# SBUF plan of the mixing buffers re-laid under the MoE unit slots, with a separate staging buffer for one late weight half and reordered first-expert unit prefetch

A Trainium2 kernel in raw Bass, reviewed for correctness before it was run.

## The reference

~~~python
import jax, jax.numpy as jnp
from jax import lax
import numpy as np
D_MODEL = 1024
BATCH = 1
SEQ = 256
DEPTH = 2
D_MIX = D_MODEL
D_POOL = D_MIX // 2
POOL_WINDOWS = (2, 4, 8, 16)
N_POOL_GROUPS = len(POOL_WINDOWS)
POOL_GROUP_DIM = D_POOL // N_POOL_GROUPS
D_ATTN = D_MIX - D_POOL
NA_HEAD_DIM = 32
NA_HEADS = D_ATTN // NA_HEAD_DIM
D_IN = D_POOL + 3 * D_ATTN
GRID_W = 64
NA_KH_MAX = 8
NA_KW = 16
D_FF = 4 * D_MODEL
N_EXPERTS = 8
TOP_K = 2
D_FF_EXPERT = (7 * D_MODEL) // 2
MOE_BLOCK = 256
RMS_EPS = 1e-6
N_DENSE = (DEPTH + 1) // 2
N_MOE = DEPTH // 2
kernel_name = 'hybrid_pool_natten_moe_encoder'
def rmsnorm(x, g):
    xf = x.astype(jnp.float32)
    y = xf * lax.rsqrt(jnp.mean(xf * xf, axis=-1, keepdims=True) + RMS_EPS)
    return (y * g.astype(jnp.float32)).astype(x.dtype)
def pool_mixer(u, pool_w, pool_scale):
    S = u.shape[1]
    uf = u.astype(jnp.float32)
    cs = jnp.concatenate([jnp.zeros_like(uf[:, :1]), jnp.cumsum(uf, axis=1)], axis=1)
    t = np.arange(S)
    outs = []
    for g, w in enumerate(POOL_WINDOWS):
        c_lo, c_hi = g * POOL_GROUP_DIM, (g + 1) * POOL_GROUP_DIM
        lo = np.clip(t - w // 2, 0, S)
        hi = np.clip(t + w - w // 2, 0, S)
        csg = cs[:, :, c_lo:c_hi]
        win_mean = (csg[:, hi] - csg[:, lo]) / (hi - lo).astype(np.float32)[None, :, None]
        delta = (win_mean - uf[:, :, c_lo:c_hi]).astype(u.dtype)
        outs.append(jnp.einsum('bsc,cd->bsd', delta, pool_w[g]))
    return jnp.concatenate(outs, axis=-1) * pool_scale
def neighbourhood_attention(q, k, v, rpb):
    B, S = q.shape[0], q.shape[1]
    rows = S // GRID_W
    kh = min(NA_KH_MAX, rows)
    qg = (q * (NA_HEAD_DIM ** -0.5)).reshape(B, rows, GRID_W, NA_HEADS, NA_HEAD_DIM)
    kg = k.reshape(B, rows, GRID_W, NA_HEADS, NA_HEAD_DIM)
    vg = v.reshape(B, rows, GRID_W, NA_HEADS, NA_HEAD_DIM)
    cols = np.arange(GRID_W)
    c0 = np.clip(cols - NA_KW // 2, 0, GRID_W - NA_KW)
    col_idx = c0[:, None] + np.arange(NA_KW)[None, :]
    dc = col_idx - cols[:, None] + (NA_KW - 1)
    def one_row(r):
        r0 = jnp.clip(r - kh // 2, 0, rows - kh)
        k_rows = lax.dynamic_slice_in_dim(kg, r0, kh, axis=1)
        v_rows = lax.dynamic_slice_in_dim(vg, r0, kh, axis=1)
        k_nb = k_rows[:, :, col_idx]
        v_nb = v_rows[:, :, col_idx]
        q_row = lax.dynamic_index_in_dim(qg, r, axis=1, keepdims=False)
        s = jnp.einsum('bchd,bicjhd->bhcij', q_row, k_nb, preferred_element_type=jnp.float32)
        dr = r0 + jnp.arange(kh) - r + (NA_KH_MAX - 1)
        bias = rpb[:, dr[:, None, None], dc[None, :, :]]
        s = s + jnp.transpose(bias, (0, 2, 1, 3)).astype(jnp.float32)[None]
        p = jax.nn.softmax(s.reshape(B, NA_HEADS, GRID_W, kh * NA_KW), axis=-1)
        p = p.reshape(B, NA_HEADS, GRID_W, kh, NA_KW).astype(v.dtype)
        return jnp.einsum('bhcij,bicjhd->bchd', p, v_nb)
    out = lax.map(one_row, jnp.arange(rows))
    return jnp.transpose(out, (1, 0, 2, 3, 4)).reshape(B, S, D_ATTN)
def swiglu(x, wg, wu, wd):
    a = jnp.einsum('bsd,df->bsf', x, wg)
    b = jnp.einsum('bsd,df->bsf', x, wu)
    return jnp.einsum('bsf,fd->bsd', jax.nn.silu(a) * b, wd)
def moe_swiglu(h, w_router, w_gate, w_up, w_down):
    B, S, D = h.shape
    T = B * S
    xt = h.reshape(T, D)
    logits = jnp.einsum('td,de->te', xt, w_router, preferred_element_type=jnp.float32)
    top_logit, top_idx = lax.top_k(logits, TOP_K)
    gates = jax.nn.softmax(top_logit, axis=-1)
    A = T * TOP_K
    e_flat = top_idx.reshape(A)
    g_flat = gates.reshape(A)
    tok_flat = jnp.repeat(jnp.arange(T, dtype=jnp.int32), TOP_K)
    order = jnp.argsort(e_flat)
    e_sorted = e_flat[order]
    counts = jnp.bincount(e_flat, length=N_EXPERTS)
    padded = (counts + MOE_BLOCK - 1) // MOE_BLOCK * MOE_BLOCK
    start = jnp.cumsum(counts) - counts
    pad_end = jnp.cumsum(padded)
    pad_start = pad_end - padded
    dest = pad_start[e_sorted] + (jnp.arange(A) - start[e_sorted])
    n_blocks = (A + MOE_BLOCK - 1) // MOE_BLOCK + N_EXPERTS
    n_rows = n_blocks * MOE_BLOCK
    row_tok = jnp.zeros((n_rows,), jnp.int32).at[dest].set(tok_flat[order])
    row_gate = jnp.zeros((n_rows,), jnp.float32).at[dest].set(g_flat[order])
    block_expert = jnp.minimum(
        jnp.searchsorted(pad_end, jnp.arange(n_blocks) * MOE_BLOCK, side='right'), N_EXPERTS - 1)
    def run_block(args):
        tok, gate, e = args
        xb = xt[tok]
        a = xb @ w_gate[e]
        b = xb @ w_up[e]
        y = (jax.nn.silu(a) * b) @ w_down[e]
        return y * gate[:, None].astype(y.dtype)
    ys = lax.map(run_block, (row_tok.reshape(n_blocks, MOE_BLOCK),
                             row_gate.reshape(n_blocks, MOE_BLOCK), block_expert))
    out = jnp.zeros((T, D), h.dtype).at[row_tok].add(ys.reshape(n_rows, D).astype(h.dtype))
    return out.reshape(B, S, D)
def setup_inputs(seed: int = 0) -> dict:
    key = jax.random.key(seed)
    ks = jax.random.split(key, 17)
    f32 = jnp.float32
    def nrm(k, shape, scale):
        return jax.random.normal(k, shape, f32) * scale
    def gain(k, shape):
        return 1.0 + 0.05 * jax.random.normal(k, shape, f32)
    return {
        'x': nrm(ks[0], (BATCH, SEQ, D_MODEL), 1.0),
        'mix_norm_pre': gain(ks[1], (DEPTH, D_MODEL)),
        'mix_norm_post': gain(ks[2], (DEPTH, D_MODEL)),
        'ffn_norm_pre': gain(ks[3], (DEPTH, D_MODEL)),
        'ffn_norm_post': gain(ks[4], (DEPTH, D_MODEL)),
        'w_in': nrm(ks[5], (DEPTH, D_MODEL, D_IN), D_MODEL ** -0.5),
        'pool_w': nrm(ks[6], (DEPTH, N_POOL_GROUPS, POOL_GROUP_DIM, POOL_GROUP_DIM), POOL_GROUP_DIM ** -0.5),
        'pool_scale': gain(ks[7], (DEPTH, D_POOL)),
        'na_rpb': nrm(ks[8], (DEPTH, NA_HEADS, 2 * NA_KH_MAX - 1, 2 * NA_KW - 1), 0.1),
        'w_out': nrm(ks[9], (DEPTH, D_MIX, D_MODEL), D_MIX ** -0.5),
        'dense_w_gate': nrm(ks[10], (N_DENSE, D_MODEL, D_FF), D_MODEL ** -0.5),
        'dense_w_up': nrm(ks[11], (N_DENSE, D_MODEL, D_FF), D_MODEL ** -0.5),
        'dense_w_down': nrm(ks[12], (N_DENSE, D_FF, D_MODEL), D_FF ** -0.5),
        'moe_router': nrm(ks[13], (N_MOE, D_MODEL, N_EXPERTS), D_MODEL ** -0.5),
        'moe_w_gate': nrm(ks[14], (N_MOE, N_EXPERTS, D_MODEL, D_FF_EXPERT), D_MODEL ** -0.5),
        'moe_w_up': nrm(ks[15], (N_MOE, N_EXPERTS, D_MODEL, D_FF_EXPERT), D_MODEL ** -0.5),
        'moe_w_down': nrm(ks[16], (N_MOE, N_EXPERTS, D_FF_EXPERT, D_MODEL), D_FF_EXPERT ** -0.5),
    }
def reference(x, mix_norm_pre, mix_norm_post, ffn_norm_pre, ffn_norm_post, w_in, pool_w,
              pool_scale, na_rpb, w_out, dense_w_gate, dense_w_up, dense_w_down,
              moe_router, moe_w_gate, moe_w_up, moe_w_down):
    B, S, _ = x.shape
    h = x
    for layer in range(DEPTH):
        hn = rmsnorm(h, mix_norm_pre[layer])
        proj = jnp.einsum('bsd,de->bse', hn, w_in[layer])
        u = proj[..., :D_POOL]
        q = proj[..., D_POOL:D_POOL + D_ATTN].reshape(B, S, NA_HEADS, NA_HEAD_DIM)
        k = proj[..., D_POOL + D_ATTN:D_POOL + 2 * D_ATTN].reshape(B, S, NA_HEADS, NA_HEAD_DIM)
        v = proj[..., D_POOL + 2 * D_ATTN:].reshape(B, S, NA_HEADS, NA_HEAD_DIM)
        y_pool = pool_mixer(u, pool_w[layer], pool_scale[layer])
        y_na = neighbourhood_attention(q, k, v, na_rpb[layer])
        mix = jnp.einsum('bse,ed->bsd', jnp.concatenate([y_pool, y_na], axis=-1), w_out[layer])
        h = h + rmsnorm(mix, mix_norm_post[layer])
        hn = rmsnorm(h, ffn_norm_pre[layer])
        j = layer // 2
        if layer % 2 == 0:
            f = swiglu(hn, dense_w_gate[j], dense_w_up[j], dense_w_down[j])
        else:
            f = moe_swiglu(hn, moe_router[j], moe_w_gate[j], moe_w_up[j], moe_w_down[j])
        h = h + rmsnorm(f, ffn_norm_post[layer])
    return h
_drawn_inputs = setup_inputs
def setup_inputs(seed=0):
    import zlib
    import numpy as np
    out = dict(_drawn_inputs(seed))
    spreads = {}
    factors = {}
    for name, (base, spread) in spreads.items():
        noise = np.random.default_rng([zlib.crc32(name.encode()), seed]).standard_normal(out[name].shape)
        drawn = base * np.exp(spread * noise) if base else spread * noise
        out[name] = __import__('jax').numpy.asarray(drawn.astype(out[name].dtype))
    for name, factor in factors.items():
        out[name] = (out[name] * factor).astype(out[name].dtype)
    return out
~~~

## The kernel before

This version passed the check below.

Parts that the change does not touch are left out, as marked.

~~~python
from contextlib import ExitStack
import concourse.bass as bass
from concourse import mybir
from concourse.alu_op_type import AluOpType as ALU
ACT = mybir.ActivationFunctionType
AX = mybir.AxisListType
F32 = mybir.dt.float32
F32R = mybir.dt.float32r
I32 = mybir.dt.int32
P = 128
D = 1024
DT = D // P
S = 256
NT = S // P
DEPTH = 2
C4 = 512
C2 = 256
HEADS = 16
HD = 32
ROWS, COLS = 4, 64
QC = 32
WIN = 40
WIN0 = 24
KWIN = 16
RPB_H, RPB_R = 15 * 31, 31
SEEN = 3 * RPB_R + (WIN - 1) + 8 + 1
WORDS = -(-4 * 4 * SEEN // 32) * 32
RW = 3 * RPB_H + SEEN
MASKED = -1e30
EPS = 1e-6
POOL_PAD = 8
FE = 3584
DBLOCKS = 4096 // C4
NE = 8
CAP = 96
PAIR = 64
ITEM_CAP = (PAIR, CAP, CAP, PAIR, CAP, PAIR, CAP, PAIR)
ITEM_RANK = (0, 1, 2, 5, 3, 6, 4, 7)
EXTRA = 5
ITEMS = NE + EXTRA
FH = FE // 2
FJ = FH // 4
DJ = D // 4
FT = FH // P
Q = 32
TG = CAP // Q
GROUPS = 8
RING = 3
STAGE = 3
MIX_LOADS = 6
DENSE_LOADS = 3 * DBLOCKS
MOE0 = 2 * MIX_LOADS + DENSE_LOADS
EARLY_UNITS = (8, 16)
SHIFT = 64
UNIT = FE
SLOTS = 12
H_SLOT = 11
EXTRA_SLOTS = 8
def ffn_order(blocks):
    order = [("gate", 0), ("up", 0)]
    for b in range(1, blocks):
        order += [("gate", b), ("down", b - 1), ("up", b)]
    return order + [("down", blocks - 1)]
DENSE = ffn_order(DBLOCKS)
FILL_ENGINE = (0, 1, 0, 0, 0, 1, 0, 1)
FILLS = (FILL_ENGINE.count(0), FILL_ENGINE.count(1))
UNITS = 3 * DT
EXTRA_TURNS = UNITS // EXTRA_SLOTS
HALF_UNITS = DT // 2
BANKS = 2 * TG
PARTS = BANKS - 1
N_UNITS = NE * UNITS
LAST_CUT = UNIT - D
SLOT_OF = [n % SLOTS for n in range(N_UNITS - 1)] + [0]
assert N_UNITS % SLOTS == 0 and H_SLOT not in SLOT_OF[N_UNITS - SLOTS + H_SLOT:]
LOADS = [SLOT_OF[:n].count(SLOT_OF[n]) + 1 for n in range(N_UNITS)]
TAKEN = [max([m for m in range(n) if SLOT_OF[m] == SLOT_OF[n]], default=-1) for n in range(N_UNITS)]
assert UNITS % EXTRA_SLOTS == 0 and HALF_UNITS * UNIT == FT * D
K_ID, K_TRI, K_ONE = 0, P, 2 * P
K_IOTA = 3 * P
K_MASK = K_IOTA + P
K_EDGE = K_MASK + 2 * WIN
K_LT = K_EDGE + 64
K_KEY = K_LT + 64
K_RANK = K_KEY + NE
K_EID = K_RANK + NE
K_CAP = K_EID + NE
K_ZERO = K_CAP + NE
K_EPS = K_ZERO + 2
K_SUM = K_EPS + 1
K_ALL = K_SUM + NE
def mixing_first_load(layer):
    return layer * (MIX_LOADS + DENSE_LOADS)
def hybrid_encoder(nc, x, mix_pre, mix_post, ffn_pre, ffn_post, w_in, pool_w, pool_scale, rpb,
                   w_out, d_gate, d_up, d_down, router, e_gate, e_up, e_down, consts, out):
    with ExitStack() as ctx:
        def sem(name):
            return ctx.enter_context(nc.semaphore(name))
        plan_top = [-(-nc.sbuf_base // 32) * 32]
        def sb(name, shape, dt=F32, over=None, skip=0):
            size = 4
            for n in shape[1:]:
                size *= n
            if over is None:
                at = plan_top[0]
                plan_top[0] += -(-size // 32) * 32
            else:
                at = addr[over] + skip
            addr[name] = at
            return nc.alloc_sbuf_tensor_at(name, shape, dt, offset=at)
        addr = {}
        early = sb("early", [P, len(EARLY_UNITS) * UNIT])
        bias = sb("bias", [P, HEADS * 2 * ROWS * WIN])
        qT = sb("qT", [P, 4, S])
        kT = sb("kT", [P, 4, S])
        sb("shift", [P, SHIFT // 4])
        ring = [sb("ring0", [P, 8 * C4])]
        vv = sb("vv", [P, NT, C4])
        ring += [sb(f"ring{k}", [P, 8 * C4]) for k in range(1, RING)]
        ring_lo = [sb(f"ring_lo{k}", [P, 8 * C4], F32R, over=f"ring{k}") for k in range(RING)]
        w_hi = sb("w_hi", [P, STAGE, 8 * C2], F32R)
        prob_b = sb("prob_b", [P, 2, 4, ROWS, COLS])
        uT = sb("uT", [P, 4, S + 2 * POOL_PAD])
        win_a = sb("win_a", [P, S + 2 * POOL_PAD])
        pt23 = sb("pt23", [P, 2, D])
        sb("gap", [P, (addr["early"] + 4 * UNIT * H_SLOT - plan_top[0]) // 4])
        h = sb("h", [P, NT, D])
        gpost = sb("gpost", [P, D])
        router_sb = sb("router_sb", [P, DT, Q])
        rows = sb("rows", [8, P])
        cols = sb("cols", [P, 8])
        sb("spare", [P, (addr["early"] + 4 * UNIT * SLOTS - plan_top[0]) // 4])
        hs = sb("hs", [P, NT, D])
        hT_hi = sb("hT_hi", [P, DT, S], F32R)
        hT_lo = sb("hT_lo", [P, DT, S], F32R)
        gpre = sb("gpre", [P, D])
        cst = sb("cst", [P, K_ALL])
        st = sb("st", [P, 64])
        prob = sb("prob", [P, 2, 4, ROWS, COLS])
        poolw = sb("poolw", [P, 4, P])
        ypT_lo = sb("ypT_lo", [P, 4, S], F32R)
        delta = sb("delta", [P, 4, S])
        negmax = sb("negmax", [P, 2, 4])
        sums = sb("sums", [P, 2, 4])
        rinv = sb("rinv", [P, 2, 4])
        rt = sb("rt", [P, 512])
        item_pos = sb("item_pos", [P, NT, ITEMS + 1])
        item_gate = sb("item_gate", [P, NT, ITEMS + 1])
        cur = sb("cur", [P, 3, NT])
        plan = sb("plan", [1, 8], I32)
        order = sb("order", [1, 8], I32)
        assert plan_top[0] <= nc.sbuf_usable_end
        win_b = sb("win_b", [P, S + 2 * POOL_PAD], over="rt")
        pt01 = sb("pt01", [P, 2, D], over="hs")
        assert max(4 * RW, 3 * WORDS) <= 4 * 2 * D
        rwords = [sb("rwords_a", [P, RW], over="pt23"), sb("rwords_b", [P, RW], over="ypT_lo")]
        words0 = [sb(f"words0_{k}", [P, 4 * SEEN], over="pt23", skip=WORDS * k) for k in range(3)]
        words0.append(sb("words0_3", [P, 4 * SEEN], over="ypT_lo"))
        junk = sb("junk", [P, NT, D], over="hT_lo")
        win_c = sb("win_c", [P, S + 2 * POOL_PAD], over="ypT_lo")
        win_d = sb("win_d", [P, S + 2 * POOL_PAD], over="ypT_lo", skip=2048)
        hT_full = sb("hT_full", [P, DT, S], over="hT_hi")
        lgT = sb("lgT", [P, S], over="poolw", skip=4 * (DT * CAP + TG * DJ))
        ypT_hi = sb("ypT_hi", [P, 4, S], F32R, over="hT_hi", skip=SHIFT)
        yaT_hi = sb("yaT_hi", [P, 4, S], F32R, over="hT_lo", skip=SHIFT)
        yaT_lo = sb("yaT_lo", [P, 4, S], F32R, over="hT_hi", skip=4 * 4 * S + SHIFT)
        dhid_hi = sb("dhid_hi", [P, 4, S], F32R, over="qT", skip=SHIFT)
        dhid_lo = sb("dhid_lo", [P, 4, S], F32R, over="kT", skip=SHIFT)
        dsilu = sb("dsilu", [P, 2, C4], over="vv")
        facc = sb("facc", [P, NT, D], over="prob")
        hid = sb("hid", [P, 2, TG, FJ], over="hT_hi")
        e = hid[:, :, :, :].rearrange("p h s (t r) -> p h s t r", r=Q)
        hidp = sb("hidp", [P, 2, FT, Q], over="hT_hi", skip=4 * 2 * TG * FJ)
        xT = sb("xT", [P, TG, DT, Q], over="poolw")
        y = sb("y", [P, TG, DJ], over="poolw", skip=4 * DT * CAP)
        pickw = sb("pickw", [P, NT, TG * P], over="poolw", skip=4 * (DT * CAP + TG * DJ))
        pick = sb("pick", [P, NT, CAP], over="poolw", skip=4 * (DT * CAP + TG * DJ + NT * TG * P))
        spread = sb("spread", [P, NT, TG, P], over="gpre")
        units = [sb(f"unit{k}", [P, UNIT], over="early", skip=4 * UNIT * k) for k in range(SLOTS)]
        ident = cst[:, K_ID:K_ID + P]
        tri = cst[:, K_TRI:K_TRI + P]
# ... lines 182 to 189 left out
        edge = cst[:, K_EDGE:K_EDGE + 64].rearrange("p (g s e) -> p g s e", g=4, s=2)
        before = cst[:, K_LT:K_LT + 64].rearrange("p (e f) -> p e f", e=NE)
        biasv = bias[:, :].rearrange("p (h b i j) -> p h b i j", h=HEADS, b=2, i=ROWS)
        def query_order(ap):
            v = ap.rearrange("p (r b c) -> p r b c", b=2, r=ROWS)
            a = [list(d) for d in v.ap]
            return bass.AP(v.tensor, v.offset + QC - 1, a[:-1] + [[-1, QC]])
        def token_order(ap):
            v = ap.rearrange("p (n c) -> p n c", c=QC)
            a = [list(d) for d in v.ap]
            return bass.AP(v.tensor, v.offset + QC - 1, a[:-1] + [[-1, QC]])
        def heads_out(part):
            b, m0, m1 = ((0, 0, 4), (1, 0, 2), (1, 2, 4))[part]
            views = [a[:, m0:m1, :].rearrange("p e (r c) -> p (e r) c", r=ROWS)[:, :, QC * b:QC * (b + 1)]
                     for a in (yaT_hi, yaT_lo)]
            return views + [token_order(pd[:, b * C4 + m0 * P:b * C4 + m1 * P])]
        def probs(g):
            return (prob, prob_b)[g // 4][:, g % 2]
        def pt(k):
            t = pt01 if k < 2 else pt23
            return t[:, k % 2, :].rearrange("p (k m q) -> p k m q", k=2, m=4)
        def columns_half(ap, c):
            return ap.rearrange("p (t n) -> p t n", t=DT)[:, :, c * C2:(c + 1) * C2]
        def half_of(a, c, by_rows):
            if by_rows:
                return a[:, c * 8 * C2:(c + 1) * 8 * C2].rearrange("p (t n) -> p t n", t=2)
            return columns_half(a, c)
        def halves(n):
            seq, c = n // 2, n % 2
            by_rows = rows_first(seq)
            hi = w_hi[:, n % STAGE, :].rearrange("p (t n) -> p t n", t=2 if by_rows else DT)
            return half_of(ring[seq % RING], c, by_rows), hi, half_of(ring_lo[seq % RING], c, by_rows)
        def rows_first(seq):
            j = seq % (MIX_LOADS + DENSE_LOADS)
            return 4 <= j < MIX_LOADS or (j >= MIX_LOADS and DENSE[j - MIX_LOADS][0] == "down")
        psum = ctx.enter_context(nc.psum_tensor("psum", [P, 8 * C4], F32))
        pa, pb, pc, pd = (psum[:, 2 * C4 * n:2 * C4 * (n + 1)] for n in range(4))
        half_landed = [sem(f"half_landed{i}") for i in range(2)]
        w_landed = [sem(f"w_landed{i}") for i in range(RING)]
        unit_landed = [sem(f"unit_landed{i}") for i in range(SLOTS)]
        unit_done = sem("unit_done")
        hi_ready = sem("hi_ready")
        first_hi = sem("first_hi")
        split_ready = sem("split_ready")
        half_done = sem("half_done")
        cst_landed = sem("cst_landed")
        ident_landed = sem("ident_landed")
        x_landed = sem("x_landed")
        rows_landed = sem("rows_landed")
        poolw_landed = sem("poolw_landed")
        gpre0_landed = sem("gpre0_landed")
        gpre_landed = sem("gpre_landed")
        gpost_landed = sem("gpost_landed")
        router_landed = sem("router_landed")
        rwords_landed = [[sem(f"rwords_landed{layer}_{i}") for i in range(4)] for layer in range(DEPTH)]
        bias_part = sem("bias_part")
        zeros_ready = sem("zeros_ready")
        eps_ready = sem("eps_ready")
        cols_tp = sem("cols_tp")
        cols_ready = sem("cols_ready")
        squares = sem("squares")
# ... lines 251 to 261 left out
        prob_ready = sem("prob_ready")
        turned = sem("turned")
        pt_ready = sem("pt_ready")
        pv_done = sem("pv_done")
# ... lines 266 to 351 left out
        MH = 2 * MOE0
# ... lines 353 to 383 left out
        def _(sp):
# ... lines 385 to 387 left out
            def load(seq, src, tiles):
                if seq >= RING:
                    sp.wait_ge(half_done, 2 * (seq - RING) + 2)
                dst = ring[seq % RING][:, :].rearrange("p (t n) -> p t n", t=tiles)
                if seq < 2:
                    sp.dma_start(dst[:, :, 0:C2], src[:, :, 0:C2]).then_inc(half_landed[seq], 16)
                    dst, src = dst[:, :, C2:C4], src[:, :, C2:C4]
                if seq == 1:
                    load_rwords(sp, 0, 0)
                sp.dma_start(dst, src).then_inc(w_landed[seq % RING], 16)
                if seq == 0:
                    sp.dma_start(cst[:, P:K_ALL], consts[:, P:K_ALL]).then_inc(cst_landed, 16)
# ... lines 400 to 406 left out
            def load_mixing(layer):
# ... lines 408 to 412 left out
                load(s0 + 5, wo[:, 0:4, :], 4)
            def load_unit(i, expert, u):
                part, v = u // DT, u % DT
                if part == 2:
                    src = e_down[0, expert].rearrange("e (h p t) n -> p (e h) (t n)", h=2, p=P)
                    at = v % HALF_UNITS * UNIT
                    src = src[:, v // HALF_UNITS, at:at + UNIT]
                else:
                    src = (e_gate, e_up)[part][0, expert].rearrange("e (t p) n -> p (e t) n", p=P)[:, v, :]
                slot = unit_slot(i, u)
                if isinstance(i, int) and (i, u) == (NE - 1, UNITS - 1):
                    sp.dma_start(units[slot][:, 0:LAST_CUT], src[:, 0:LAST_CUT]).then_inc(unit_landed[slot], 16)
                    sp.dma_start(units[slot][:, LAST_CUT:UNIT], src[:, LAST_CUT:UNIT]).then_inc(last_landed, 16)
                    return
                sp.dma_start(units[slot][:, :], src).then_inc(unit_landed[slot], 16)
            zeroth = slice(0, 1)
            load_mixing(0)
            for j, (what, b) in enumerate(DENSE):
                cut = slice(b * C4, (b + 1) * C4)
                if what == "down":
                    load(MIX_LOADS + j, by_tile(d_down[0, cut]), 4)
                else:
                    w = d_gate if what == "gate" else d_up
                    load(MIX_LOADS + j, by_tile(w[0])[:, :, cut], DT)
                if j in EARLY_UNITS:
                    load_unit(0, zeroth, EARLY_UNITS.index(j))
            load_mixing(1)
            sp.wait_ge(scored, GROUPS * DEPTH)
            load_unit(0, zeroth, 2)
            load_unit(0, zeroth, 3)
            sp.wait_ge(half_done, MH - 4)
            load_unit(0, zeroth, 4)
            sp.wait_ge(pv_done, GROUPS * DEPTH)
            sp.wait_ge(half_done, MH - 2)
            load_unit(0, zeroth, 5)
            sp.wait_ge(half_done, MH)
            for u in range(6, 10):
                load_unit(0, zeroth, u)
            sp.wait_ge(delta_ready, 3 * DEPTH)
            sp.wait_ge(delta_dve_ready, DEPTH)
            load_unit(0, zeroth, 10)
            sp.wait_ge(h_parked, 16 * NT)
            sp.wait_ge(hs_ready, 2 * 4)
            sp.wait_ge(logits_done, 1)
            load_unit(0, zeroth, 11)
            for u in range(SLOTS, UNITS):
                sp.wait_ge(unit_done, TAKEN[u] + 1)
                load_unit(0, zeroth, u)
            sp.wait_ge(order_ready, 1)
            for i in range(1, NE):
                expert = bass.ds(sp.value_load(order[0:1, i:i + 1], min_val=0, max_val=NE - 1), 1)
                for u in range(UNITS):
                    sp.wait_ge(unit_done, TAKEN[i * UNITS + u] + 1)
                    load_unit(i, expert, u)
            sp.wait_ge(unit_done, max(n for n in range(N_UNITS) if SLOT_OF[n] == H_SLOT) + 1)
            sp.dma_start(h[:, :, :], out[0].rearrange("(t p) n -> p t n", p=P)).then_inc(h_back, 16)
            sp.dma_start(gpost[:, :], ffn_post[1].partition_broadcast(P)).then_inc(gpost_back, 16)
            sp.wait_ge(plan_ready, 1)
            extra = sp.value_load(plan[0:1, 7:8], min_val=0, max_val=EXTRA)
            with sp.Fori(0, EXTRA) as n:
                with sp.If(n < extra):
                    expert = bass.ds(sp.value_load(plan[0:1, bass.ds(n, 1)], min_val=0, max_val=NE - 1), 1)
                    for u in range(UNITS):
                        sp.wait_ge(unit_done, (n + NE) * UNITS + max(u - EXTRA_SLOTS + 1, 0))
                        load_unit(n + NE, expert, u)
            for t in range(NT):
                sp.wait_ge(h_ready, 2 * 3 + t + 1)
                sp.dma_start(out[0, t * P:(t + 1) * P, :], h[:, t, :]).then_inc(out_landed, 16)
            sp.wait_ge(out_landed, 16 * NT)
        @block.gpsimd
        def _(pool):
# ... lines 484 to 497 left out
            def build_bias(layer):
                for quarter in range(4):
                    pool.wait_ge(rwords_landed[layer][quarter], 64)
                    for b in range(2):
                        at = word_buffer(layer, quarter)[:, 8 - 8 * b:]
                        words = bass.AP(at.tensor, at.offset,
                                        [list(at.ap[0]), [RPB_H if layer else SEEN, 4], [RPB_R, ROWS], [1, WIN]])
                        m = mask[:, b, :].unsqueeze(1).unsqueeze(1).broadcast_to([P, 4, ROWS, WIN])
                        first = 8 * (quarter // 2) + quarter % 2
                        pool.tensor_tensor(biasv[:, first:first + 7:2, b], words, m, ALU.add).then_inc(bias_part, 1)
# ... lines 508 to 516 left out
            def plan_items():
# ... lines 518 to 530 left out
                def sum_last(dst, src, n):
                    while n > 2:
                        n //= 2
                        lo, hi = (src[..., 0:n], src[..., n:2 * n])
                        link(pool.tensor_tensor(lo, lo, hi, ALU.add))
                    link(pool.tensor_tensor(dst, src[..., 0:1], src[..., 1:2], ALU.add))
                def by_expert(ap):
# ... lines 538 to 629 left out
        def _(pe):
# ... lines 631 to 638 left out
            def open_half(n, dsts, half):
# ... lines 640 to 650 left out
                for kind, (k, tok) in ((1, (0, hT_lo)), (2, (1, hT_hi))):
                    if kind == 2:
                        pe.wait_ge(split_ready, half + 1)
                    for f in range(2):
                        for dt in range(DT):
                            if kind == 1 and f == 0 and dt % 4 == 0:
                                pe.wait_ge(hT_ready, 4 * n + 3 + dt // 4)
                            ins = mm(dsts[f], w[k][:, dt, f * P:(f + 1) * P], tok[:, dt, :],
                                     start=False, stop=kind == 2 and dt == DT - 1, skip_group_check=True)
                ins.then_inc(half_done, 1)
            def keep_busy(bank, still, moving, n):
                for _ in range(n):
# ... lines 663 to 676 left out
            def mixing(layer):
                h0 = 2 * mixing_first_load(layer)
                def fill(f, part):
# ... lines 680 to 692 left out
                    if part == 1:
                        ins.then_inc(half_done, 1)
                def scores(g):
                    b, mp, rp = g // 4, g % 4 // 2, g % 2
# ... lines 697 to 699 left out
                    if g:
                        pe.wait_ge(scored, GROUPS * layer + g)
                    for mi in range(2):
                        for ri in range(2):
# ... lines 704 to 710 left out
                def turn(g):
                    pe.wait_ge(prob_ready, GROUPS * layer + g + 1)
                    if g or layer:
                        pe.wait_ge(pt_ready, GROUPS * layer + g)
                    for kt in range(2):
                        for m in range(4):
                            ins = pe.transpose(pb[:, kt * C4 + m * P:kt * C4 + (m + 1) * P],
                                               probs(g)[:, m, 2 * kt:2 * kt + 2, :].rearrange("p i j -> p (i j)"),
                                               ident)
                    ins.then_inc(turned, 1)
                def values(pair):
                    b, mp = pair // 2, pair % 2
                    pe.wait_ge(pt_ready, GROUPS * layer + 2 * pair + 2)
                    if pair < 2:
                        wait_fill(pe, layer, 4 + pair)
# ... lines 726 to 746 left out
                def project(half, src):
                    for et in range(2):
                        for t in range(NT):
                            ins = project_part(half, et, t, src)
                    ins.then_inc(half_done, 1)
                def project_last(src):
                    def step(half, et, t, j):
# ... lines 754 to 763 left out
                    for j in range(2):
                        for half in (2, 3):
                            for et in range(2):
                                ins = step(half, et, 1, j)
                            if (j, half) != (0, 2):
                                ins.then_inc(half_done if j else bank_done, 1)
                if layer == 0:
                    pe.wait_ge(rows_landed, 16)
# ... lines 772 to 793 left out
                values(3)
                project_tile(0, 1, (yaT_hi, yaT_lo)).then_inc(half_done, 1)
                pe.wait_ge(poolw_landed, 16 * (layer + 1))
                wait_fill(pe, layer, 6)
# ... lines 798 to 807 left out
            def dense():
# ... lines 809 to 814 left out
                def last_down(j, b):
# ... lines 816 to 822 left out
                    for n in range(2):
                        for c in range(2):
                            for f in range(2):
                                ins = down(j, b, c, f, 1, n)
                            if (n, c) != (0, 0):
                                ins.then_inc(half_done if n else bank_done, 1)
                for j, (what, b) in enumerate(DENSE):
                    if what == "down" and b == DBLOCKS - 1:
                        last_down(j, b)
                        continue
                    for c in range(2):
# ... lines 834 to 839 left out
                        else:
# ... lines 841 to 847 left out
                            for f in range(2):
                                for dt in range(DT):
                                    ins = product(bank[:, f * S:(f + 1) * S], [w[:, dt, f * P:(f + 1) * P] for w in parts],
                                                  (hT_hi[:, dt, :], hT_lo[:, dt, :]), dt == 0, dt == DT - 1)
                        ins.then_inc(half_done, 1)
            def routing():
                pe.wait_ge(router_landed, 16)
# ... lines 855 to 923 left out
            def expert_item(i, groups, before, after, first=False, last=False, extra=False):
# ... lines 925 to 933 left out
                def project_hidden(half, u, tiles, s):
                    for t in tiles:
                        for j in range(4):
                            at = t * D + j * DJ
                            w = units[unit_slot(i, u + at // UNIT)][:, at % UNIT:at % UNIT + DJ]
                            ins = mm(down_out[s][quad(j)], e[:, half, s, t, :], w, start=half == t == 0 and s != 2,
                                     stop=half == 1 and t == FT - 1, skip_group_check=s == 2)
# ... lines 941 to 1009 left out
                    combine_end(i, groups)
            pe.wait_ge(zeros_ready, 1)
            keep_busy(pd, win_a[:, 0:P], win_a[:, 0:S], 12)
            pe.wait_ge(ident_landed, 16)
            transposes(0)
            mixing(0)
            transposes(1)
            dense()
            transposes(2)
            mixing(1)
            transposes(3)
            routing()
            for i in range(NE):
                g = [ITEM_CAP[n] // Q for n in (max(i - 1, 0), i)] + [ITEM_CAP[i + 1] // Q if i + 1 < NE else TG]
                expert_item(i, g[1], g[0], g[2], first=i == 0, last=i == NE - 1)
            extra = pe.value_load(plan[0:1, 7:8], min_val=0, max_val=EXTRA)
            with pe.Fori(0, EXTRA) as n:
                with pe.If(n < extra):
                    expert_item(n + NE, TG, TG, TG, extra=True)
        @block.scalar
        def _(act):
            counts = {"split": 0, "squares": 0}
            def split_to(n):
                while counts["split"] < n:
                    k = counts["split"]
                    seq, c = k // 2, k % 2
                    if seq < 2 and c == 0:
                        act.wait_ge(half_landed[seq], 16)
                    elif c == 0 or seq < 2:
                        act.wait_ge(w_landed[seq % RING], 16 * (seq // RING + 1))
                    if k >= STAGE:
                        act.wait_ge(half_done, k - STAGE + 1)
                    src, hi, _ = halves(k)
                    act.activation(hi, src, ACT.Copy).then_inc(hi_ready, 1)
                    counts["split"] += 1
            def root(s):
                return act.activation(s, s, ACT.Sqrt, scale=1.0 / D, bias=st[:, 40:41])
            def rms(dst, src, c):
                counts["squares"] += 1
                s = st[:, c:c + 1]
                act.activation(dst, src, ACT.Square, accum_out=s).then_inc(squares, 1)
                act.wait_ge(squares, counts["squares"])
                return root(s)
            def first_norm():
                act.wait_ge(x_landed, 16)
                for t in range(NT):
                    counts["squares"] += 1
                    act.activation(hs[:, t, :], h[:, t, :], ACT.Square, accum_out=st[:, t:t + 1]).then_inc(squares, 1)
                    act.wait_ge(squares, counts["squares"])
                    if t == 0:
                        act.wait_ge(eps_ready, 1)
                    root(st[:, t:t + 1]).then_inc(rms_pre, 1)
                for k in range(2):
                    act.wait_ge(hs_tp, k + 1)
                    act.activation(hT_hi[:, 4 * k:4 * k + 4, 0:P], pc[:, k * C4:(k + 1) * C4].rearrange(
                        "p (a n) -> p a n", a=4), ACT.Copy).then_inc(hT_hi_ready, 1)
                src, hi, _ = halves(0)
                act.wait_ge(half_landed[0], 16)
                act.activation(hi[:, 0:4, :], src[:, 0:4, :], ACT.Copy).then_inc(first_hi, 1)
                act.activation(hi[:, 4:8, :], src[:, 4:8, :], ACT.Copy).then_inc(hi_ready, 1)
                counts["split"] = 1
            def tokens_hi(n, t, k):
# ... lines 1072 to 1082 left out
            def norm_pair(n, value):
                act.preload_act_table(ACT.Sqrt)
                if n == 1:
                    act.wait_ge(bias_part, 8 * DEPTH)
                for t in range(NT):
                    post, pre = 8 + 2 * n + t, 2 * (n + 1) + t
                    for j in range(2):
                        if (t, j) == (1, 1):
                            act.wait_ge(half_done, value)
                        else:
                            act.wait_ge(bank_done, 3 * n + 2 * t + j + 1)
                        square((junk if n == 2 else pt23)[:, t, j * C4:(j + 1) * C4], (pa, pb)[t][:, j * C4:(j + 1) * C4], post + 16 * (1 - j))
                    act.wait_ge(sum_ready, 4 * n + 2 * t + 1)
                    root_of_sums(post).then_inc(rms_post, 1)
                    if t:
                        tokens_hi(n + 1, 0, 0)
                    for j in range(2):
                        act.wait_ge((h_half, h_ready)[j], 2 * n + t + 1)
                        square((junk if n == 2 else pt23)[:, t, j * C4:(j + 1) * C4], h[:, t, j * C4:(j + 1) * C4], pre + 16 * (1 - j))
                    act.wait_ge(sum_ready, 4 * n + 2 * t + 2)
                    root_of_sums(pre).then_inc(rms_pre, 1)
# ... lines 1104 to 1106 left out
            def last_norm(value):
                for t in range(NT):
                    act.wait_ge(comb_done, value + t)
                    act.wait_ge(gained, t + 1)
                    rms(by_bank(pt23[:, t, :]), total[t], 14 + t).then_inc(rms_post, 1)
            def mixing(layer):
                h0 = 2 * mixing_first_load(layer)
                def fill_q():
                    act.wait_ge(half_done, h0 + 1)
                    for m in range(2):
                        dst = qT[:, m, :].rearrange("p (b r c) -> p r b c", b=2, r=ROWS)
                        ins = act.activation(dst, query_order(pc[:, m * S:(m + 1) * S]), ACT.Copy, scale=-HD ** -0.5)
                    ins.then_inc(fill_act, 1)
                def fill(f, dst):
                    act.wait_ge(half_done, h0 + f + 1)
                    src = pc[:, (f % 2) * C4:(f % 2 + 1) * C4]
                    act.activation(dst, src.rearrange("p (a n) -> p a n", a=2), ACT.Copy).then_inc(fill_act, 1)
                def exps(g):
                    b = g // 4
                    act.wait_ge(negmax_ready, GROUPS * layer + g + 1)
                    for m in range(4):
                        p = probs(g)[:, m, :, WIN0 * b:WIN0 * b + WIN]
# ... lines 1129 to 1131 left out
                def probs_out(g):
                    act.wait_ge(turned, GROUPS * layer + g + 1)
                    if g >= 4:
                        act.wait_ge(pv_done, GROUPS * layer + g - 3)
                    act.activation((pt01 if g % 4 < 2 else pt23)[:, g % 2, :], pb[:, :], ACT.Copy).then_inc(pt_ready, 1)
                def heads(part, pairs):
                    act.wait_ge(pv_done, GROUPS * layer + pairs)
                    hi, _, src = heads_out(part)
                    act.activation(hi, src, ACT.Copy).then_inc(yaT_hi_ready, 1)
                split_to(h0 + 3)
                act.preload_act_table(ACT.Exp)
# ... lines 1143 to 1146 left out
                for g in range(GROUPS):
# ... lines 1148 to 1152 left out
                    if g == 7:
                        act.wait_ge(half_done, h0 + 8)
                        heads(0, 4)
                        heads(1, 6)
# ... lines 1157 to 1173 left out
            def dense():
                h0 = 2 * MIX_LOADS
                for j, (what, b) in enumerate(DENSE):
                    for c in range(2):
# ... lines 1178 to 1180 left out
                        if what == "gate":
                            act.wait_ge(half_done, k + 1)
                            if b:
                                act.wait_ge(dhid_ready, 2 * (b - 1) + c + 1)
# ... lines 1185 to 1241 left out
        def _(dve):
# ... lines 1243 to 1247 left out
            def split_to(n):
                while counts["split"] < n:
                    k = counts["split"]
                    dve.wait_ge(hi_ready, k + 1)
                    src, hi, lo = halves(k)
                    dve.tensor_tensor(lo, src, hi.bitcast(F32), ALU.subtract).then_inc(split_ready, 1)
                    counts["split"] += 1
            def split_part(k, part):
# ... lines 1256 to 1265 left out
            def first_norm():
# ... lines 1267 to 1279 left out
                def part(t, k):
                    return (slice(None), slice(4 * k, 4 * k + 4), slice(t * P, (t + 1) * P))
                def turned(t, k):
                    return (pc, pd)[t][:, k * C4:(k + 1) * C4].rearrange("p (a n) -> p a n", a=4)
                def lower(t, k):
# ... lines 1285 to 1288 left out
                for k in range(2):
                    dve.wait_ge(hs_tp, 2 + k + 1)
                    dve.tensor_copy(hT_hi[part(1, k)], turned(1, k)).then_inc(hT_hi_ready, 1)
                dve.wait_ge(hT_hi_ready, 4)
                lower(0, 1)
# ... lines 1294 to 1354 left out
            def mixing(layer):
                h0 = 2 * mixing_first_load(layer)
                def fill_q():
                    dve.wait_ge(half_done, h0 + 2)
                    for m in range(2, 4):
                        dst = qT[:, m, :].rearrange("p (b r c) -> p r b c", b=2, r=ROWS)
                        ins = dve.tensor_scalar(dst, query_order(pc[:, m * S:(m + 1) * S]), -HD ** -0.5, None, ALU.mult)
                    ins.then_inc(fill_dve, 1)
                def fill(f, dst):
                    dve.wait_ge(half_done, h0 + f + 1)
                    dve.tensor_copy(dst, pc[:, C4:2 * C4].rearrange("p (a n) -> p a n", a=2)).then_inc(fill_dve, 1)
                def add_bias(g):
# ... lines 1367 to 1369 left out
                    if g >= 2:
                        dve.wait_ge(turned, GROUPS * layer + g - 1)
                    dve.wait_ge(qk_done, GROUPS * layer + g + 1)
                    win = probs(g)[:, :, :, WIN0 * b:WIN0 * b + WIN]
                    sc = pa[:, :].rearrange("p (m n) -> p m n", m=4)[:, :, 0:ROWS * WIN].rearrange(
                        "p m (i j) -> p m i j", i=ROWS)
                    bs = bias[:, :].rearrange("p (k m b i j) -> p k m b i j", k=4, m=4, b=2, i=ROWS)[:, g % 4, :, b]
                    dve.tensor_tensor(win, sc, bs, ALU.subtract).then_inc(scored, 1)
                    dve.wait_ge(scored, GROUPS * layer + g + 1)
                    dve.tensor_reduce(negmax[:, g % 2, :], win, AX.XY, ALU.min).then_inc(negmax_ready, 1)
                def normalise(g):
                    win = probs(g)[:, :, :, WIN0 * (g // 4):WIN0 * (g // 4) + WIN]
                    r = rinv[:, g % 2, :]
                    dve.wait_ge(exp_done, GROUPS * layer + g + 1)
                    link(dve.reciprocal(r, sums[:, g % 2, :]))
                    for m in range(4):
                        ins = dve.tensor_scalar(win[:, m], win[:, m], r[:, m:m + 1], None, ALU.mult)
                    ins.then_inc(prob_ready, 1)
                def heads(part):
                    dve.wait_ge(yaT_hi_ready, 3 * layer + part + 1)
                    hi, lo, src = heads_out(part)
                    dve.tensor_tensor(lo, src, hi.bitcast(F32), ALU.subtract).then_inc(yaT_ready, 1)
                split_to(h0 + 3)
                if layer == 0:
# ... lines 1394 to 1418 left out
            def dense():
                h0 = 2 * MIX_LOADS
                for j, (what, b) in enumerate(DENSE):
                    for c in range(2):
# ... lines 1423 to 1425 left out
                        if what == "up":
                            dve.wait_ge(half_done, k + 1)
                            dve.wait_ge(dsilu_ready, 2 * b + c + 1)
                            buf = dsilu[:, c, :]
# ... lines 1430 to 1587 left out
_INS = ['x', 'mix_norm_pre', 'mix_norm_post', 'ffn_norm_pre', 'ffn_norm_post', 'w_in', 'pool_w', 'pool_scale',
# ... lines 1589 to 1618 left out
def kernel(**inputs):
# ... lines 1620 to 1624 left out
    for name in _INS:
        a = np.ascontiguousarray(inputs[name])
        arrays[f"in_{name}"] = a
        args.append(nc.dram_tensor(f"in_{name}", a.shape, mybir.dt.from_np(a.dtype), kind="ExternalInput").ap())
    consts = shape_constants()
    arrays["in_consts"] = consts
    args.append(nc.dram_tensor("in_consts", consts.shape, F32, kind="ExternalInput").ap())
    args.append(nc.dram_tensor("out", (1, S, D), F32, kind="ExternalOutput").ap())
# ... lines 1633 to 1636 left out
~~~

## The change

The change lets the first expert's weight units stream in earlier, while the second mixing layer is still finishing. Buffers that fall idle early (`prob_b`, `pt23`, `uT`, `win_a`) move under slots 5 and 6, and the late weight rings and `w_hi` move to slots 7 to 10. Half 70 of the weights is staged in `w_hi_end`, over the finished `prob`, so that units 7 and 8 need only `half_done` at `MH - 2`. Each `load_unit` then waits only for the last user of the bytes beneath it.

~~~diff
--- before.py
+++ after.py
@@ -49,8 +49,9 @@
 STAGE = 3
 MIX_LOADS = 6
 DENSE_LOADS = 3 * DBLOCKS
 MOE0 = 2 * MIX_LOADS + DENSE_LOADS
+HALF_OUT = 2 * MOE0 - 2
 EARLY_UNITS = (8, 16)
 SHIFT = 64
 UNIT = FE
 SLOTS = 12
@@ -115,16 +116,17 @@
         kT = sb("kT", [P, 4, S])
         sb("shift", [P, SHIFT // 4])
         ring = [sb("ring0", [P, 8 * C4])]
         vv = sb("vv", [P, NT, C4])
-        ring += [sb(f"ring{k}", [P, 8 * C4]) for k in range(1, RING)]
-        ring_lo = [sb(f"ring_lo{k}", [P, 8 * C4], F32R, over=f"ring{k}") for k in range(RING)]
-        w_hi = sb("w_hi", [P, STAGE, 8 * C2], F32R)
         prob_b = sb("prob_b", [P, 2, 4, ROWS, COLS])
+        pt23 = sb("pt23", [P, 2, D])
         uT = sb("uT", [P, 4, S + 2 * POOL_PAD])
         win_a = sb("win_a", [P, S + 2 * POOL_PAD])
-        pt23 = sb("pt23", [P, 2, D])
-        sb("gap", [P, (addr["early"] + 4 * UNIT * H_SLOT - plan_top[0]) // 4])
+        sb("gap", [P, (addr["early"] + 4 * UNIT * 7 + SHIFT - plan_top[0]) // 4])
+        ring += [sb("ring1", [P, 8 * C4])]
+        w_hi = sb("w_hi", [P, STAGE, 8 * C2], F32R)
+        ring += [sb("ring2", [P, 8 * C4])]
+        ring_lo = [sb(f"ring_lo{k}", [P, 8 * C4], F32R, over=f"ring{k}") for k in range(RING)]
         h = sb("h", [P, NT, D])
         gpost = sb("gpost", [P, D])
         router_sb = sb("router_sb", [P, DT, Q])
         rows = sb("rows", [8, P])
@@ -133,11 +135,12 @@
         hs = sb("hs", [P, NT, D])
         hT_hi = sb("hT_hi", [P, DT, S], F32R)
         hT_lo = sb("hT_lo", [P, DT, S], F32R)
         gpre = sb("gpre", [P, D])
+        prob = sb("prob", [P, 2, 4, ROWS, COLS])
         cst = sb("cst", [P, K_ALL])
         st = sb("st", [P, 64])
-        prob = sb("prob", [P, 2, 4, ROWS, COLS])
+        w_hi_end = sb("w_hi_end", [P, 8 * C2], F32R, over="prob")
         poolw = sb("poolw", [P, 4, P])
         ypT_lo = sb("ypT_lo", [P, 4, S], F32R)
         delta = sb("delta", [P, 4, S])
         negmax = sb("negmax", [P, 2, 4])
@@ -216,9 +219,10 @@
             return columns_half(a, c)
         def halves(n):
             seq, c = n // 2, n % 2
             by_rows = rows_first(seq)
-            hi = w_hi[:, n % STAGE, :].rearrange("p (t n) -> p t n", t=2 if by_rows else DT)
+            hi = w_hi_end[:, :] if n == HALF_OUT else w_hi[:, n % STAGE, :]
+            hi = hi.rearrange("p (t n) -> p t n", t=2 if by_rows else DT)
             return half_of(ring[seq % RING], c, by_rows), hi, half_of(ring_lo[seq % RING], c, by_rows)
         def rows_first(seq):
             j = seq % (MIX_LOADS + DENSE_LOADS)
             return 4 <= j < MIX_LOADS or (j >= MIX_LOADS and DENSE[j - MIX_LOADS][0] == "down")
@@ -441,17 +445,20 @@
             load_unit(0, zeroth, 2)
             load_unit(0, zeroth, 3)
             sp.wait_ge(half_done, MH - 4)
             load_unit(0, zeroth, 4)
+            sp.wait_ge(turned, GROUPS * DEPTH)
+            load_unit(0, zeroth, 5)
             sp.wait_ge(pv_done, GROUPS * DEPTH)
-            sp.wait_ge(half_done, MH - 2)
-            load_unit(0, zeroth, 5)
-            sp.wait_ge(half_done, MH)
-            for u in range(6, 10):
-                load_unit(0, zeroth, u)
             sp.wait_ge(delta_ready, 3 * DEPTH)
             sp.wait_ge(delta_dve_ready, DEPTH)
-            load_unit(0, zeroth, 10)
+            load_unit(0, zeroth, 6)
+            sp.wait_ge(half_done, MH - 2)
+            for u in (7, 8):
+                load_unit(0, zeroth, u)
+            sp.wait_ge(half_done, MH)
+            for u in (9, 10):
+                load_unit(0, zeroth, u)
             sp.wait_ge(h_parked, 16 * NT)
             sp.wait_ge(hs_ready, 2 * 4)
             sp.wait_ge(logits_done, 1)
             load_unit(0, zeroth, 11)
@@ -1036,9 +1043,11 @@
                     if seq < 2 and c == 0:
                         act.wait_ge(half_landed[seq], 16)
                     elif c == 0 or seq < 2:
                         act.wait_ge(w_landed[seq % RING], 16 * (seq // RING + 1))
-                    if k >= STAGE:
+                    if k == HALF_OUT:
+                        act.wait_ge(turned, GROUPS * DEPTH)
+                    elif k >= STAGE:
                         act.wait_ge(half_done, k - STAGE + 1)
                     src, hi, _ = halves(k)
                     act.activation(hi, src, ACT.Copy).then_inc(hi_ready, 1)
                     counts["split"] += 1
~~~

## The check

The check is the build for the chip, then a run in the instruction-level simulator with its race detector on. The run must end, and the outputs must be finite and agree with the reference within bounds. The ways it can end:

A. it passes
B. a data race: two accesses to the same memory (SBUF, PSUM or DRAM) that nothing orders, a PSUM bank conflict among them
C. a semaphore race: a wait that different increments can meet, or an increment or clear that is not ordered with a wait and can change what the wait sees
D. deadlock or hang: instructions wait on each other for ever, whether the build finds the cycle, the simulator stops, or the run times out
E. NaN or inf turns up in an output or on the way
F. wrong values: finite, but they differ from the reference by more than the check allows
G. a read of memory that was never written or still holds another tile's data, or an access out of bounds
H. the build refuses the kernel: no space, an operand or instruction that the hardware rules do not allow, or a check of the builder such as low-precision accumulation
I. the chip stops the program with an error

## The review, before the run

The main risk is a DMA into a slot whose old tenant is still being read. The byte offsets below are relative to `early`. A unit is 4·3584 = 14336 bytes.

**Layout after the change**
- `early` ends at 28672, `bias` at 49152, `qT` at 53248, `kT` at 57344 and `shift` at 57408.
- `ring0` is 57408–73792, `vv` 73792–77888, `prob_b` 77888–86080 and `pt23` 86080–94272.
- `uT` is 94272–98624, `win_a` 98624–99712, and the gap runs to 100416, so its size is positive.
- `ring1` is 100416–116800, `w_hi` 116800–141376, `ring2` 141376–157760, and `h` starts at 157760.
- The `spare` tile still has 416 bytes, so the plan builds.

**Unit 4** (57344–71680) covers `shift` and `ring0`. Sequence 33 is halves 66 and 67, and `half_done >= MH - 4 = 68` covers them. Safe.

**Unit 5** (71680–86016) covers the tail of `ring0`, all of `vv`, and `prob_b` except its last 64 bytes.
- The waits in front of it are now `scored`, `half_done >= 68` and `sp.wait_ge(turned, GROUPS * DEPTH)`.
- `turned` at 16 retires `prob_b`, because `turn(7)` is its last reader. It does not retire `vv`.
- `vv` is shaped `[P, NT, C4]`, tokens by 512 value columns. It is the V operand of `values(pair)`, whose body is left out, but `wait_fill(pe, layer, 4 + pair)` waits for the V fills.
- In layer 1, `values(3)` begins with `pe.wait_ge(pt_ready, GROUPS * layer + 2 * pair + 2)`, which is `pt_ready >= 16`.
- The sixteenth `pt_ready` comes from `probs_out(7)`, which itself waits for `turned >= 16`. So `values(3)` always runs after the event that releases this DMA.
- `half_done >= 68` counts only the eight w_in halves of layer 1. The sixty-ninth increment comes from `project_tile(0, 1, ...)`, after `values(3)`.
- Nothing orders SP's write of 73792–77888 after PE's reads. The old code had `sp.wait_ge(pv_done, GROUPS * DEPTH)` before unit 5; it now stands one line after that load.
- With the detector on, the DMA write and the PE read are an unordered pair whatever the timing. Without it, late heads could take expert weights as V.

**Unit 6** (86016–100352) covers the last 64 bytes of `prob_b`, `pt23`, `uT`, `win_a` and part of the gap. `turned`, `pv_done`, `delta_ready` and `delta_dve_ready` all precede it. `norm_pair(2)` squares into `junk` rather than `pt23`. Safe in the code shown.

**Units 7 and 8** (100352–129024) cover `ring1`, `w_hi` stage 0 and half of stage 1.
- Sequence 34 is halves 68 and 69, retired at `half_done >= 70`.
- Stage 0 was last used by half 69.
- Stage 1 would have been half 70's, but `HALF_OUT = 70` goes to `w_hi_end`, so its last user is half 67. Safe.

**Units 9 and 10** hold stage 2 (half 71) and `ring2` (sequence 35). They wait for 72. Unit 11 overlaps `ring2` by 64 bytes and comes later still. Safe.

**`w_hi_end` over `prob`**
- Both are 8192 bytes. `prob` serves groups 0–3 only, so `turned >= 16` is more than enough.
- `halves(70)` gives ACT and DVE the same view, and PE presumably uses it too. The two-row rearrange fits.
- `facc` shares these bytes. Its MoE use should follow the mixing output.

**Deadlock.** ACT waits for `turned` before half 70, and `turn(7)` needs `exps(7)`, `normalise(7)` and `probs_out(6)`. This would hang only if ACT or DVE reached split 70 earlier in its own stream. ACT waits for `half_done >= h0 + 8` only at `g == 7`, which suggests the split comes later. The lines are left out, so a small risk remains.

**Numerics and dtypes.** The same F32R copies and subtractions run, only at other addresses. The move of `prob` ahead of `cst` keeps sizes and alignment. `last_norm` writes `pt23` under slot 6 after `comb_done`, when that slot's last unit is consumed.

The least trusted place is `load_unit(0, zeroth, 5)` behind `turned` alone, with `vv` beneath it.

Chances: A 4%, B 88%, C 1%, D 3%, E 0.5%, F 2.5%, G 0.5%, H 0.5%, I 0%.

Forecast: B.

## The result

The version failed with a data race.

~~~text
RaceCondition: Single-core race (core 0)
READ(vv_55) without proper synchronization with prior op WRITE(unit5_125) that updates unit_landed5 to 16, but this READ only waited on unit_landed5 >= 0. The prior op is SDMA packets on HWDGE queue of SP (qSPDynamicHW) engines 0,1,2,3,4,5,6,7,8,9,10,11,12,13,14,15 (#63 on engine 0).
Prior Instruction I-234 :  SP DMACopy wait:S[turned]>=16 out=[dt.float32@unit5_125_set:[[3584, 128], [1, 3584]]] in=[dt.float32@in_moe_w_gate_set+2293760:[[3584, 128], [1, 3584]]] queue=qSPDynamicHW mode=Copy oob_is_err=True cce_op=AluOpType.bypass single_packet=False ant_dge_precooked=True  update:S[unit_landed5]+=16
Current Instruction I-5268 :  PE Matmult wait:S[pt_ready]>=16 out=[dt.float32@psum_set+3840:[[4096, 32], [1, 128]]] in=[dt.float32@pt23_57_set:[[2048, 128], [1, 128]], dt.float32@vv_55_set+256:[[1024, 128], [1, 32]]] start_tensor_calc=True stop_tensor_calc=False tile_size=(128, 32) tile_position=(0, 0) 
~~~

## The repair

A later version passed the same check. Against the failing version:

~~~diff
--- before.py
+++ after.py
@@ -440,21 +440,20 @@
                     load(MIX_LOADS + j, by_tile(w[0])[:, :, cut], DT)
                 if j in EARLY_UNITS:
                     load_unit(0, zeroth, EARLY_UNITS.index(j))
             load_mixing(1)
             sp.wait_ge(scored, GROUPS * DEPTH)
             load_unit(0, zeroth, 2)
             load_unit(0, zeroth, 3)
             sp.wait_ge(half_done, MH - 4)
             load_unit(0, zeroth, 4)
-            sp.wait_ge(turned, GROUPS * DEPTH)
+            sp.wait_ge(pv_done, GROUPS * DEPTH)
             load_unit(0, zeroth, 5)
-            sp.wait_ge(pv_done, GROUPS * DEPTH)
             sp.wait_ge(delta_ready, 3 * DEPTH)
             sp.wait_ge(delta_dve_ready, DEPTH)
             load_unit(0, zeroth, 6)
             sp.wait_ge(half_done, MH - 2)
             for u in (7, 8):
                 load_unit(0, zeroth, u)
             sp.wait_ge(half_done, MH)
             for u in (9, 10):
                 load_unit(0, zeroth, u)
~~~

## Why

**The fault.** The lines at fault are in the SP stream:

`sp.wait_ge(turned, GROUPS * DEPTH)`
`load_unit(0, zeroth, 5)`
`sp.wait_ge(pv_done, GROUPS * DEPTH)`

Unit 5 fills bytes 71680–86016 counted from `early`. `vv` occupies 73792–77888, wholly inside it. The change did not move `vv`, because everything planned before it is unchanged. In the old plan unit 5 also lay over `vv`, and beside it over the front of `ring1`.

The old load therefore had two waits that mattered: `pv_done` for `vv`, and `half_done` at `MH - 2` for `ring1`. By the order of the PE stream the second also came after `values(3)`, so either one covered `vv`. The new plan puts `prob_b` where the front of `ring1` was. `turned` is the right wait for `prob_b`, so for those bytes it rightly replaces the `half_done` wait. The `pv_done` wait, whose tenant had not moved, was put behind the load as well, and then no wait in front of the load covered `vv`.

**Order of events in layer 1.**
1. PE runs `turn(7)`, which ends with `ins.then_inc(turned, 1)` and brings `turned` to 8 + 8 = 16.
2. Two streams are now released. ACT's `probs_out(7)` waits for `turned` at 16, copies `pb` into `pt23` and brings `pt_ready` to 16. SP, having passed `half_done` at 68, issues the DMA for unit 5.
3. PE runs `values(3)`, whose wait is `pt_ready` at 8 + 6 + 2 = 16. Its matmuls read `vv`.

So `turned` at 16 precedes both the write and the read, and nothing joins the two. PE does not wait for `unit_landed[5]` before that read, and SP does not wait for `values(3)` before that write.

**The tool's message fits.** The DMA source offset is 2293760 = 5 · 128 · 3584, which is unit 5 of `e_gate`, and its wait is `turned` at 16. The matmul writes `psum` at 3840 = 3072 + 512 + 256. That is `pd` with b = 1 and m = 2, the second pair of that half, and so `values(3)`. Its wait is `pt_ready` at 16. "Only waited on unit_landed5 >= 0" says that PE had not waited for that DMA before this read.

**The repair.** The `pv_done` wait now stands in front of `load_unit(0, zeroth, 5)`. `pv_done` reaches 16 only when all the value products of both layers are done. This is read from the waits of `probs_out` and `heads`, since the increments are in lines left out. The write is then ordered after the last read of `vv`, which is a cure and not a silencing.

Dropping the `turned` wait cures nothing, but it loses nothing either. `values(3)` needs `pt_ready` at 16, which needs `turned` at 16, so `pv_done` implies it. Unit 6 still comes after `pv_done`, because that wait moved earlier.

The new layout, `HALF_OUT`, `w_hi_end`, ACT's own wait for `turned`, and the waits for units 7 to 10 are unchanged in the passing version. They have nothing to do with the fault.

**Not settled.** The run stopped at this pair, so it does not show whether the DMA's bytes had reached `vv` when the matmul read it, or how wrong the output would have been. Adding the `pv_done` wait while keeping `turned` should also pass; not run.

## On a chip

Harm is possible: nothing in the code holds the DMA back until `values(3)` has read `vv`, so `values(3)` could multiply by expert gate weights in place of V and give finite, wrong attention output, while the weights themselves would land intact. The Trainium skill's architecture overview calls unsynchronised access by independent engines to the same memory a real hazard. No chip run is shown, so how often the DMA would win is open.

## The review in hindsight

The review was right, and it named both the load and the buffer. The deciding step was to list every tenant under unit 5 and test the new wait against each one: "`turned` at 16 retires `prob_b`, because `turn(7)` is its last reader. It does not retire `vv`."

It then showed that the read comes later than the releasing event, through `probs_out(7)` and `pt_ready` at 16. It also closed the other possible guard by noting that `half_done` at 68 stops short of `values(3)`. The tool printed `turned` at 16 as the wait of the DMA and `pt_ready` at 16 as the wait of the matmul.

One sentence is loose: "`half_done >= 68` counts only the eight w_in halves of layer 1." The counter is cumulative, and 68 is the 60 halves before layer 1 plus those eight. The conclusion is not affected.

## What to carry to other kernels

When a memory plan is re-laid under a prefetch, list by byte range every old tenant of each slot, and match each tenant's last read and last write to a wait in front of the load. A tenant that did not move still needs a wait that follows its last reader, even when its neighbour has changed. A wait on a producer stage, here the transposes, says nothing about a consumer that starts only after that same stage.
